# A change to a kernel

A Trainium2 kernel in raw Bass. Each change is traced through the code before it is run; then its result is given, and at the end why.

## The inputs

From the reference program:

~~~python
D_MODEL = 1024
BATCH = 1
SEQ = 2048
DEPTH = 1
CHUNK = 64
HEAD_DIM = 64
ROPE_THETA = 10000.0
EPS = 1e-6
MASK_VALUE = -1e30
BRANCH_W = D_MODEL // 2
N_BRANCH = 3
SWA_HEADS = BRANCH_W // HEAD_DIM
SWA_KV_HEADS = 2
SWA_WINDOW = 128
SWA_WIN_CHUNKS = SWA_WINDOW // CHUNK
DSA_HEADS = BRANCH_W // HEAD_DIM
IDX_HEADS = 4
IDX_DIM = 64
DSA_TOPK_MAX = 256
DSA_QBLOCK = 128
MEM_LEN = 256
MEM_HEADS = 4
MEM_HEAD_DIM = BRANCH_W // MEM_HEADS
A_Q = SWA_HEADS * HEAD_DIM
A_KV = SWA_KV_HEADS * HEAD_DIM
B_Q = DSA_HEADS * HEAD_DIM
B_KV = HEAD_DIM
B_QI = IDX_HEADS * IDX_DIM
B_KI = IDX_DIM
B_WI = IDX_HEADS
C_Q = MEM_HEADS * MEM_HEAD_DIM
GATE_COLS = N_BRANCH * D_MODEL
SPLIT_SIZES = (A_Q, A_KV, A_KV, BRANCH_W,
               B_Q, B_KV, B_KV, B_QI, B_KI, B_WI, BRANCH_W,
               C_Q, BRANCH_W,
               GATE_COLS)
IN_COLS = sum(SPLIT_SIZES)
kernel_name = "hybrid_swa_sink_dsa_memxattn_gated"
_drawn_inputs = setup_inputs
def setup_inputs(seed: int = 0) -> dict:
    key = jax.random.key(seed)
    ks = jax.random.split(key, 12)
    x = jax.random.normal(ks[0], (BATCH, SEQ, D_MODEL), jnp.float32)
    mem = jax.random.normal(ks[1], (BATCH, MEM_LEN, D_MODEL), jnp.float32)
    offsets = jax.random.randint(ks[2], (BATCH, 1), 0, 16, dtype=jnp.int32) * CHUNK
    positions = (jnp.arange(SEQ, dtype=jnp.int32)[None, :] + offsets).astype(jnp.int32)
    g_in = 1.0 + 0.02 * jax.random.normal(ks[3], (DEPTH, D_MODEL), jnp.float32)
    w_in = jax.random.normal(ks[4], (DEPTH, D_MODEL, IN_COLS), jnp.float32) * D_MODEL ** -0.5
    attn_sinks = 0.5 * jax.random.normal(ks[5], (DEPTH, SWA_HEADS), jnp.float32)
    g_mem = 1.0 + 0.02 * jax.random.normal(ks[6], (DEPTH, D_MODEL), jnp.float32)
    w_mem_kv = jax.random.normal(ks[7], (DEPTH, D_MODEL, 2 * BRANCH_W), jnp.float32) * D_MODEL ** -0.5
    w_branch = jax.random.normal(ks[8], (DEPTH, N_BRANCH, BRANCH_W, D_MODEL), jnp.float32) * BRANCH_W ** -0.5
    w_out = jax.random.normal(ks[9], (DEPTH, D_MODEL, D_MODEL), jnp.float32) * D_MODEL ** -0.5
    g_final = 1.0 + 0.02 * jax.random.normal(ks[10], (D_MODEL,), jnp.float32)
    return {'x': x, 'mem': mem, 'positions': positions, 'g_in': g_in, 'w_in': w_in,
            'attn_sinks': attn_sinks, 'g_mem': g_mem, 'w_mem_kv': w_mem_kv,
            'w_branch': w_branch, 'w_out': w_out, 'g_final': g_final}
def setup_inputs(seed=0):
    import zlib
    import numpy as np
    out = dict(_drawn_inputs(seed))
    spreads = {}
    factors = {'g_in': 8.0, 'attn_sinks': 8.0, 'g_mem': 8.0, 'g_final': 2.922}
    for name, (base, spread) in spreads.items():
        noise = np.random.default_rng([zlib.crc32(name.encode()), seed]).standard_normal(out[name].shape)
        drawn = base * np.exp(spread * noise) if base else spread * noise
        out[name] = __import__('jax').numpy.asarray(drawn.astype(out[name].dtype))
    for name, factor in factors.items():
        out[name] = (out[name] * factor).astype(out[name].dtype)
    return out
~~~

## The kernel

This version passes the check below. Parts that the changes do not touch are left out, as marked.

~~~python
from contextlib import ExitStack
import numpy as np
import concourse.bass as bass
from concourse import mybir
F32, F32R, I32 = mybir.dt.float32, mybir.dt.float32r, mybir.dt.int32
F16, I8, U8 = mybir.dt.float16, mybir.dt.int8, mybir.dt.uint8
ALU = mybir.AluOpType
ACT = mybir.ActivationFunctionType
AX = mybir.AxisListType
P = 128
D, SEQ, MEM = 1024, 2048, 256
KC = D // P
BW = D // 2
BC = BW // P
T = 512
NG = SEQ // T
NT = T // P
CHUNK, HD = 64, 64
TOPK = 256
EPS = 1e-6
# ... lines 21 to 27 stand in the diff
B_Q, B_KV, B_QI, B_KIW, B_Z = 1280, 1792, 1920, 2176, 2244
C_Q, C_Z, GATES = 2756, 3268, 3780
def admissible(g, tt):
    return max(TOPK, g * T + (tt + 1) * P)
def chunked(keys, most=1024):
    n = -(-keys // most)
    size = -(-keys // (n * 32)) * 32
    return [(c, min(size, keys - c)) for c in range(0, keys, size)]
class Step:
    def __init__(self, kind, role=None, source=None, src=None, which=None, branch=None, g=None, i=None,
# ... lines 38 to 44 stand in the diff
        self.moving, self.n_tok, self.first, self.keys, self.chunks, self.exps = moving, n_tok, first, keys, chunks, exps
# ... lines 46 to 55 stand in the diff
    def take(name, k=1):
        n[name] += k
        return n[name] - k
    def event(name):
        count[name] += 1
        return name, count[name]
    def unit(role, src, col, width=P, moving="h", n_tok=T, into=steps, **more):
        st = Step("unit", role=role, src=src, col=col, width=width, moving=moving,
                  n_tok=n_tok, wt=take("wt"), u=take("u"), **more)
        if role == "up":
            st.x = n["x"] - 2
            take("u")
# ... lines 68 to 85 left out
    def turned(specs, beside=(), counting=None):
        units = []
        for k in range(len(specs) + 2):
            if k >= 2 and units[k - 2].role in ("kv", "qi", "kiw", "q", "ak"):
                steps.append(Step("halve", unit=units[k - 2], k=units[k - 2].k, before=n["stacked"]))
            if k < len(specs):
                role, src, col, more = specs[k]
                units.append(unit(role, src, col, **more))
            elif beside:
                role, src, col, more = beside[k - len(specs)]
                unit(role, src, col, **more)
            if k >= 2:
                st = units[k - 2]
                banks = {"kv": 2, "qi": 4, "kiw": 1, "q": 2, "ak": 4}.get(st.role, 0)
                if banks:
                    steps.append(Step("restack", unit=st, tr=take("tr", banks), k=st.k))
                    n["stacked"] = n["tr"]
            if 1 <= k <= len(specs):
                st = units[k - 1]
                if st.role not in ("av", "mv"):
                    st.k = take("k")
                steps.append(Step("turn", unit=st, tr=take("tr")))
                if counting is not None:
                    select_bits(counting, PER_TURN)
    def prepare(source, g):
        steps.append(Step("prepare", source=source, g=g, used=n["pv"]))
    def finish(g):
# ... lines 113 to 127 stand in the diff
                last = min(PRODUCTS, first + upto - at)
                here.append((un, first, last))
                at += last - first
        return to
    def attention(branch, g, units, front, end, used=None):
        if branch == "b":
            items, keys = [(tt, p) for tt in range(NT) for p in range(4)], T * (g + 1)
        elif branch == "a":
            items, keys = [(th, p) for p in range(4) for th in range(2)], NT * 256
        else:
            items, keys = [(None, h) for h in range(4)], NT * 256
        group = Step("attention", branch=branch, g=g, slots=min(4, 3 * SEQ // keys), items=[], used=used)
        for tt, h in items:
            it = Step("item", tt=tt, h=h, pv=take("pv"), chunks=[], exps=[])
            it.i = len(group.items)
            it.keys = admissible(g, tt) if branch == "b" else keys
# ... lines 144 to 149 stand in the diff
                for c, size in chunked(it.keys, T):
                    it.chunks.append((e, c, size, take("s")))
                    s_freed.append(event("dve_s") if branch == "b" else ("p_exp", n["e"] + len(it.chunks)))
                for c, size in chunked(it.keys, 1024 if branch == "b" else T):
                    it.exps.append((e, c, size, take("e")))
            it.groups = -(-it.keys // (2 * P)) if branch == "b" else 2
            it.tr, it.p = take("tr", it.groups), take("p", it.groups)
            group.items.append(it)
            it.parts = counted(g, {"a": PER_A, "c": PER_C}[branch]) if branch != "b" else None
            if (branch, h) == ("b", 3) or (branch, tt) == ("a", 1) or branch == "c":
                it.scale = take("tr")
                take("norms")
        group.behind = 1
        places = [(-1, 0)] + [(it.i, j) for it in group.items for j in range(it.groups)] + [(len(items), 0)]
        group.woven = spread_over(units, places, front, end)
        steps.append(group)
    def counted(g, k):
        first = n["counted"]
        n["counted"] = min(first + k, SEARCHED)
        return range(first, n["counted"])
    def select_bits(g, k):
        steps.append(Step("count", g=g, parts=counted(g, k)))
    def branch_units(which, g, first, last):
        units = []
        for at in range(first, last):
            m, part = 2 * (at // 3), at % 3
            if part < 2:
                unit("gate", "w_in", GATES + which * D + (m + part) * P, m=m + part, into=units)
            else:
                unit("up", "w_branch", m * P, width=2 * P, moving="y", m=m, which=which, y=n["y"],
                     first=(which == 2), g=g, into=units)
        return units
# ... lines 182 to 194 left out
    for g in range(NG):
        n["counted"] = 0
        if g == 0:
            norm("x", g)
        z_c = gates_of(C_Z, g)
        turned([("kv", "w_in", B_KV, dict(g=g)),
                ("qi", "w_in", B_QI, dict(g=g, i=0)),
                ("qi", "w_in", B_QI + P, dict(g=g, i=1)),
                ("kiw", "w_in", B_KIW, dict(g=g, width=HD + 4))], beside=z_c[:2])
        if g:
            finish(g - 1)
        st = Step("index", g=g, keys=T * (g + 1), parts=[], tr=n["tr"])
        for tt in range(NT):
            for c, size in chunked(admissible(g, tt)):
                for h in range(4):
                    banks = []
                    for first, part in chunked(size, T):
                        banks.append((first, part, take("s")))
                        s_freed.append(event("act_s"))
                    st.parts.append((tt, h, c, size, banks, take("rel")))
# ... lines 215 to 221 stand in the diff
            select_bits(g, PER_UNIT)
        attention("c", g, branch_units(2, g, 0, 2), 12, 0, queries.used)
        split_y()
# ... lines 225 to 231 stand in the diff
        split_y()
        z_b = gates_of(B_Z, g)
        for role, src, col, more in z_b[:2]:
            unit(role, src, col, **more)
# ... lines 236 to 242 stand in the diff
            if st.role != "up":
                continue
            if st.m:
                steps.append(Step("split_m", g=g, m=st.m - 2, x=st.evac - 1))
# ... lines 247 to 251 left out
        if g + 1 < NG:
            norm("x", g + 1)
# ... lines 254 to 258 left out
def hybrid_block(nc, x, mem, positions, g_in, w_in, attn_sinks, g_mem, w_mem_kv, w_branch, w_out,
                 g_final, out):
    steps, units, pj_freed, s_freed, x_freed = order_of_work()
# ... lines 262 to 272 left out
    w_split = nc.dram_tensor("w_split", (each, P, 4 * BC * P), F32, kind="Internal").ap()
    ctx = ExitStack()
    with ctx:
        at = [(nc.sbuf_base + 63) // 64 * 64]
        def sb(name, shape, dt=F32, offset=None):
            size = int(np.prod(shape[1:])) * {U8: 1, I8: 1, F16: 2}.get(dt, 4)
            if offset is None:
                offset, at[0] = at[0], at[0] + (size + 31) // 32 * 32
            return nc.alloc_sbuf_tensor_at(name, shape, dt, offset=offset)
        def region(size):
            at[0] += size
            return at[0] - size
        def sem(name):
            return ctx.enter_context(nc.semaphore(name))
# ... lines 287 to 291 left out
        vS = sb("vS", [P, SEQ // P * 2 * HD], F32R)
# ... lines 293 to 299 left out
        rows = sb("rows", [P, NT, D], offset=score_at + 2 * SEQ * 4)
# ... lines 301 to 308 left out
        zs = sb("zs", [P, BC, T], offset=zs_at)
# ... lines 310 to 313 left out
        prob = sb("prob", [P, 3, SEQ], offset=p_at)
        xs = sb("xs", [P, NT, D], offset=p_at)
        squared = sb("squared", [P, D], offset=p_at + 16384)
        angles = sb("angles", [P, 4, NT, 32], offset=p_at + 20480)
        fT = sb("fT", [P, 2, T], offset=p_at)
        t1 = sb("t1", [P, T], offset=p_at + 4096)
        t2 = sb("t2", [P, T], offset=p_at + 6144)
        stack = sb("stack", [P, 2, 1024], F32R, offset=p_at + 8192)
        wkA = sb("wkA", [P, 2, P + T], F32R, offset=p_at + 16384)
        wv_early = sb("wv_early", [P, 3, 2, P], F32R, offset=p_at + 21504)
        pt_at = region(8192)
        ptH, ptL = (sb(n, [P, 2, T], F32R, offset=pt_at + o) for n, o in (("ptH", 0), ("ptL", 4096)))
        rel = sb("rel", [P, 2, 1024], offset=pt_at)
        sg = sb("sg", [P, 2, T])
        flags_at = region(5120)
        flags = sb("flags", [P, SEQ], F16, offset=flags_at)
        wkB = sb("wkB", [P, 2, P + T], F32R, offset=flags_at)
        wv_late = sb("wv_late", [P, 2, SEQ], F32R, offset=score_at)[:, :, admissible(NG - 1, 1):]
        wv_late = wv_late.rearrange("p b (a c) -> p b a c", c=P)
# ... lines 333 to 339 stand in the diff
        wi = sb("wi", [P, NT, 4])
        inv = sb("inv", [P, 32])
        posi, posf = sb("posi", [P, SEQ // P], I32), sb("posf", [P, SEQ // P])
# ... lines 343 to 354 left out
        assert at[0] <= nc.sbuf_usable_end, at[0]
        ang, turns, *folded = (angles[:, i, :, :] for i in range(4))
        def t1_heads(nh):
            return t1[:, 0:NT * nh * HD].rearrange("p (n c) -> p n c", c=HD)
# ... lines 359 to 362 left out
        def held(it, e=0):
            return prob[:, :, :].rearrange("p a c -> p (a c)")[:, it.first[e]:it.first[e] + it.keys]
        def width(it, j, branch):
            return min(T, 2 * it.keys - j * T) if branch == "b" else T
        def due(st, i):
# ... lines 368 to 374 stand in the diff
            return at, [min(t + 1, ticks - 1) for t in last]
        def ended(un, first, last):
            return [half for half in range(2) if first < 12 * half + 12 <= last and (half or un.role == "up")]
        def half_of(parts, j):
            return parts[j * len(parts) // 2:(j + 1) * len(parts) // 2]
        def paired(ap, n):
            return ap.unsqueeze(2).broadcast_to([P, ap.shape[1], n])
        def stack_view(which, nh):
            return stack[:, which, 0:NT * nh * P].rearrange("p (n a c) -> p n a c", a=2, c=HD)
        def twice(ap, n):
            return ap.unsqueeze(2).broadcast_to([P, n, 2, HD])
# ... lines 386 to 391 left out
        PJ = [ctx.enter_context(nc.psum_tensor(f"PJ{i}", [P, T], F32)) for i in range(2)]
        PV = ctx.enter_context(nc.psum_tensor("PV", [P, T], F32))
        TR = [ctx.enter_context(nc.psum_tensor(f"TR{i}", [P, T], F32)) for i in range(2)]
        SC = [ctx.enter_context(nc.psum_tensor(f"SC{i}", [P, T], F32)) for i in range(3)]
        names = """mem_rows_in x_in rows_in half_done small_in gfin_in raw_in0 raw_in1 pair_out0 pair_out1
            pair_in00 pair_in01 pair_in10 pair_in11 mem_out mem_in store
# ... lines 398 to 404 stand in the diff
        pair_in = [[S["pair_in00"], S["pair_in01"]], [S["pair_in10"], S["pair_in11"]]]
        block = ctx.enter_context(nc.Block())
        freed_by = {n: S[n] for n in ("act_pj", "dve_pj", "act_s", "dve_s", "p_exp", "pool_x")}
# ... lines 408 to 415 left out
        gates = [st for st in units if st.role == "gate"]
        norms = [st for st in steps if st.kind == "norm"]
        spreads = [it.scale for st in steps if st.kind == "attention" for it in st.items if it.scale is not None]
# ... lines 419 to 426 left out
        def _(sp):
# ... lines 428 to 442 left out
            def load_pair(wt):
                sp.wait_ge(pair_out[wt % 2], 16 * stores_before(wt))
                at = w_split[(wt - once) % each].rearrange("p (h n) -> p h n", h=2)
                for half, done in enumerate((S["half_done"], S["tile_done"])):
                    sp.wait_ge(done, wt - 1)
                    to = pairs[:, wt % 2, half].rearrange("p a c -> p (a c)").bitcast(F32)
                    sp.dma_start(to, at[:, half, :]).then_inc(pair_in[wt % 2][half], 16)
# ... lines 450 to 463 left out
            for st in steps:
                if st.kind == "prepare" and st.source == "x":
                    if st.g:
                        sp.wait_ge(S["dve_pv"], st.used)
# ... lines 468 to 479 left out
                elif st.kind == "load_rows":
                    sp.wait_ge(S["pool_x"], st.x)
                    sp.dma_start(rows[:, :, :], x_v[st.g]).then_inc(S["rows_in"], 16)
                    sp.dma_start(gfin[:, :], g_final.unsqueeze(0).broadcast_to([P, D])).then_inc(S["gfin_in"], 16)
                elif st.kind == "finish":
                    sp.wait_ge(S["out_ready"], st.g + 1)
                    sp.dma_start(out_v[st.g], rows[:, :, :]).then_inc(S["store"], 16)
# ... lines 487 to 491 left out
        def _(pe):
            def transposes(tr, blocks, parts=False):
                if tr >= 2:
                    pe.wait_ge(S["tr_free"], tr - 1)
                for at_col, src in blocks:
                    k, m = src.shape[0], int(np.prod(src.shape[1:]))
                    bank = TR[tr % 2][0:m, at_col:at_col + k]
# ... lines 499 to 503 left out
            def scores(it, branch, g, chunks=None):
                for e, c, size, s in it.chunks if chunks is None else [it.chunks[n] for n in chunks]:
                    wait_free(pe, s_freed, s, 3)
                    bank = SC[s % 3]
# ... lines 508 to 511 left out
                    for o in range(0, size if branch != "b" else 0, 256):
                        i = (c + o) // 256
                        if branch == "a":
# ... lines 515 to 519 left out
                            nc.tensor.matmul(bank[:, o:o + 256], lhs, wkA[:, kv, keys], start=False, stop=False)
                            last = nc.tensor.matmul(bank[:, o:o + 256], lhs, wkB[:, kv, keys], start=False, stop=True)
                        else:
                            tok = slice(i * P, (i + 1) * P)
                            qh, ql = qst[:, it.h, tok], qst[:, 4 + it.h, tok]
                            nc.tensor.matmul(bank[:, o:o + 256], qh, mKH[:, it.h, :], start=True, stop=False)
                            nc.tensor.matmul(bank[:, o:o + 256], qh, mKL[:, it.h, :], start=False, stop=False)
                            last = nc.tensor.matmul(bank[:, o:o + 256], ql, mKH[:, it.h, :], start=False, stop=True)
                    last.then_inc(S["s_full"], 1)
            def turned(it, branch, j):
# ... lines 530 to 534 left out
                else:
                    if j == 0:
                        pe.wait_ge(S["p_exp"], it.exps[-1][3] + 1)
                    order = [e * 2 + t for t in range(2) for e in range(2)] if branch == "a" else range(NT)
# ... lines 539 to 545 stand in the diff
                bank = PV
                end = j == it.groups - 1
                blocks = {"a": 2, "b": width(it, j, branch) // 256, "c": 1}[branch]
                for b in range(blocks):
                    if branch == "c":
                        vh, vl = mVH[:, j, it.h * P:(it.h + 1) * P], mVL[:, j, it.h * P:(it.h + 1) * P]
# ... lines 552 to 566 stand in the diff
                transposes(it.scale, [(i * P, spread_rden[:, i * P:(i + 1) * P]) for i in range(NT)])
            def projected(st, first, last):
                mH, mL = {"y": (ysH, ysL), "m": (mergedH, mergedL), "h": (hH, hL)}[st.moving]
                up = st.role == "up"
# ... lines 571 to 591 left out
            def beside(st, place):
                for un, first, last in st.woven.get(place, ()):
                    projected(un, first, last)
            pe.wait_ge(S["consts"], 1)
            for st in steps:
                if st.kind == "norm":
                    nt, tokens = source_rows(st)
                    pe.wait_ge(S["scaled"], norms.index(st) + 1)
# ... lines 600 to 629 left out
                elif st.kind == "attention":
# ... lines 631 to 634 left out
                    else:
                        pe.wait_ge(S["tr_free"], st.items[0].tr)
                    items, branch = st.items, st.branch
                    scores(items[0], branch, st.g)
                    beside(st, (-1, 0))
                    behind = []
                    for i, it in enumerate(items):
                        for j in range(it.groups):
                            turned(it, branch, j)
                            behind.append((it, j))
                            if len(behind) > st.behind:
                                done, group = behind.pop(0)
                                products(done, branch, group)
                            if i + 1 < len(items):
                                scores(items[i + 1], branch, st.g, [n for n, at in enumerate(due(st, i)[0]) if at == j])
# ... lines 650 to 658 stand in the diff
                        tt, half = divmod(j, 2)
                        transposes(st.tr + j, [(m * P, ob[:, 4 * half + m, tt * P:(tt + 1) * P]) for m in range(4)])
        @block.scalar
        def _(act):
            def split_hi(wt):
                un = units[wt]
# ... lines 665 to 669 left out
                nc.scalar.activation(hi_of(un), blocks_of(raw[wt % 2][:, :, :], un), ACT.Copy).then_inc(S["hi_ready"], 1)
# ... lines 671 to 681 left out
            def exps(it, branch, head=0):
                scale = (P if branch == "c" else HD) ** -0.5
                slot, sums = held(it, head), psum[:, it.norm % 2, :, :]
                if it.norm >= 2:
                    act.wait_ge(S["rden_ready"], it.norm - 1)
                if branch == "b":
# ... lines 688 to 690 left out
                    for i, (_, first, size, _) in enumerate(part for part in it.exps if part[0] == head):
                        part, col = slot[:, first:first + size], 2 * it.h + head
                        nc.scalar.activation(part, part, ACT.Exp, bias=low, scale=-1.0,
                                             accum_out=sums[:, i, col:col + 1]).then_inc(S["p_exp"], 1)
                else:
# ... lines 696 to 699 left out
                    for _, first, size, s in it.chunks:
                        for o in range(0, size, 256):
                            i = (first + o) // 256
                            last = nc.scalar.activation(slot[:, first + o:first + o + 256], SC[s % 3][:, o:o + 256], ACT.Exp,
                                                        bias=nmx[:, it.m % 2, i:i + 1], scale=scale,
                                                        accum_out=sums[:, 0, of + i:of + i + 1])
                        last.then_inc(S["p_exp"], 1)
            def turned_hi(it, branch, j):
                tr, p = it.tr + j, it.p + j
                act.wait_ge(S["tr_full"], tr + 1)
                if p >= 2:
                    act.wait_ge(S["pv_done"], p - 1)
                cols = slice(0, width(it, j, branch))
                nc.scalar.activation(ptH[:, p % 2, cols], TR[tr % 2][:, cols], ACT.Copy).then_inc(S["pt_hi"], 1)
            def signs_of(g, bits_done):
                for done in bits_done:
                    act.wait_ge(S["thr_ready"], 32 * g + done + 1)
                    for tt in range(2, NT):
                        keys = admissible(g, tt)
                        if n_signs[0]:
                            act.wait_ge(S["signed"], n_signs[0])
# ... lines 721 to 726 stand in the diff
                    act.wait_ge(S["tile_done"], st.wt + 1)
                if st.wt + 2 < split_end:
                    split_hi(st.wt + 2)
                bank = PJ[st.u % 2][0:min(st.width, P), 0:st.n_tok]
                if st.role in ("kv", "qi", "kiw", "q", "ak", "av", "mv"):
                    if st.f >= 2:
                        act.wait_ge(S["tr_full"], turns_of[st.f - 2] + 1)
                    nc.scalar.activation(staged(st)[0:st.width, 0:st.n_tok], bank, ACT.Copy).then_inc(S["act_pj"], 1)
                elif st.role in ("mk", "cq"):
                    hi = mKH[:, st.h, :] if st.role == "mk" else qst[:, st.i, :]
                    nc.scalar.activation(hi, bank, ACT.Copy).then_inc(S["act_pj"], 1)
                elif st.role == "z":
                    if st.y:
                        act.wait_ge(S["y_lo"], st.y)
                    nc.scalar.activation(zs[:, st.i, :], bank, ACT.Tanh, scale=0.5).then_inc(S["act_pj"], 1)
                elif st.role == "gate":
                    wait_free(act, x_freed, st.x)
                    nc.scalar.activation(sg[:, st.x % 2, :], bank, ACT.Tanh, scale=0.5).then_inc(S["act_pj"], 1)
                elif st.role == "out":
                    nc.scalar.activation(ob[:, st.m, :], bank, ACT.Copy).then_inc(S["act_pj"], 1)
            def beside(st, place):
                for un, _, last in st.woven.get(place, ()):
                    if last == PRODUCTS:
                        emptied(un)
# ... lines 751 to 754 left out
            for st in steps:
# ... lines 756 to 765 left out
                elif st.kind == "sines":
                    for i, table in enumerate((sin, cos)):
                        act.wait_ge(S["ang_ready"], 2 * st.g + i + 1)
                        nc.scalar.activation(table[:, :, :], folded[i], ACT.Sin).then_inc(S["sin_ready"], 1)
                elif st.kind == "norm":
                    nt = 2 if st.source == "mem" else NT
                    for k in range(KC):
                        act.wait_ge(S["tr_full"], st.tr + k + 1)
                        nc.scalar.activation(hH[:, k, 0:nt * P], TR[(st.tr + k) % 2][:, 0:nt * P], ACT.Copy,
                                             scale=gcol[:, 0 if st.source == "mem" else 1, k:k + 1]).then_inc(S["h_hi"], 1)
# ... lines 776 to 779 left out
                elif st.kind == "halve":
                    un = st.unit
                    act.wait_ge(S["roped"], st.k + 1)
                    if st.k:
                        act.wait_ge(S["tr_full"], st.before)
# ... lines 785 to 790 left out
                elif st.kind == "index":
                    beside(st, -1)
                    for place, (tt, h, c, size, banks, n) in enumerate(st.parts):
                        if n >= 2:
                            act.wait_ge(S["rel_used"], n - 1)
                        for first, part, s in banks:
                            act.wait_ge(S["s_full"], s + 1)
                            nc.scalar.activation(rel[:, n % 2, first:first + part], SC[s % 3][:, 0:part], ACT.Relu).then_inc(S["act_s"], 1)
                        beside(st, place)
                elif st.kind == "count":
                    signs_of(st.g, st.parts)
                elif st.kind == "attention":
                    items, branch = st.items, st.branch
                    heads = range(2 if branch == "b" else 1)
                    for head in heads:
                        exps(items[0], branch, head)
                    beside(st, (-1, 0))
# ... lines 808 to 813 stand in the diff
                                        exps(items[i + 1], branch, head)
# ... lines 815 to 820 stand in the diff
                    for k in range(BC):
                        nc.scalar.activation(ysH[:, k, :], zs[:, k, :], ACT.Copy, scale=0.5).then_inc(S["y_hi"], 1)
                elif st.kind == "split_m":
                    act.wait_ge(S["pool_x"], st.x)
                    for m in range(st.m, st.m + 2):
                        nc.scalar.activation(mergedH[:, m, :], merged[:, m, :], ACT.Copy, scale=0.5).then_inc(S["m_hi"], 1)
                elif st.kind == "finish":
                    act.wait_ge(S["tr_free"], st.tr + 2 * NT)
                    squares(NT, rows)
# ... lines 830 to 832 left out
        def _(pool):
# ... lines 834 to 843 left out
            def added(st, halves=(0, 1)):
                if 1 in halves and st.wt + 2 < split_end:
                    split_lo(st.wt + 2)
                if st.role == "up" and not st.first:
                    for half in halves:
                        pool.wait_ge(S["dve_pj"], st.used + half)
                        sum_m = merged[:, st.m + half, :]
                        nc.gpsimd.tensor_tensor(sum_m, sum_m, sg[:, (st.x + half) % 2, :], ALU.add).then_inc(S["pool_x"], 1)
            def beside(st, place):
                for un, first, last in st.woven.get(place, ()):
                    added(un, ended(un, first, last))
            def spread(it, branch):
                pool.wait_ge(S["rden_ready"], it.norm + 1)
                if it.norm:
                    pool.wait_ge(S["tr_full"], spreads[it.norm - 1] + 1)
# ... lines 859 to 869 left out
            link(nc.gpsimd.affine_select(out=made[:, :], in_=made[:, :], compare_op=ALU.not_equal, fill=1.0,
                                         base=0, pattern=[[-1, P]], channel_multiplier=1))
# ... lines 872 to 885 left out
            for st in steps:
# ... lines 887 to 899 left out
                elif st.kind == "halve":
# ... lines 901 to 904 left out
                    if un.role in ("q", "kiw"):
                        last = nc.gpsimd.tensor_tensor(stack_view(0, nh)[:, :, 1, :], t1_heads(nh), hi[:, :, 0, :], ALU.subtract)
                    else:
                        last = nc.gpsimd.tensor_tensor(stack_view(1, nh), twice(t1_heads(nh), NT * nh), hi, ALU.subtract)
                    last.then_inc(S["stack_lo"], 1)
        @block.vector
        def _(dve):
# ... lines 912 to 916 left out
            TT, TS, STT = nc.vector.tensor_tensor, nc.vector.tensor_scalar, nc.vector.scalar_tensor_tensor
            n_root, n_squares = [0], [0]
            def inverse_rms(tiles):
# ... lines 920 to 923 left out
                TS(v, ssq[:, 0:tiles], 1.0 / D, EPS, ALU.mult, ALU.add).then_inc(S["var_ready"], 1)
# ... lines 925 to 933 left out
            def tables(g):
                full, parts = 2 * np.pi, []
# ... lines 936 to 942 left out
                for i in range(2):
# ... lines 944 to 950 left out
                    TS(folded[i], folded[i], 3.1415925, -3.1415925, ALU.min, ALU.max).then_inc(S["ang_ready"], 1)
            def rope(un, tr, k):
                bank = TR[tr % 2]
# ... lines 954 to 959 left out
                if un.role == "kv":
                    parts = vS[:, un.g * T:(un.g + 1) * T].rearrange("p (t a c) -> p t a c", t=NT, a=2)
# ... lines 962 to 978 left out
                TT(a[:, :, 1, :], a[:, :, 1, :], b[:, :, 1, :], ALU.add).then_inc(S["roped"], 1)
# ... lines 980 to 982 left out
            def window_values(un, tr):
                dve.wait_ge(S["tr_full"], tr + 1)
                if un.role == "av":
                    src = TR[tr % 2][:, :].rearrange("p (n a c) -> p n a c", a=2, c=HD)
                    parts = [(src[:, 0:2], wv_early[:, 1:3]), (src[:, 2:4], wv_late[:, :])]
                    parts = [(values, to[:, :, :, 0:HD], to[:, :, :, HD:P]) for values, to in parts]
                else:
                    hi, lo = (m[:, :, un.h * P:(un.h + 1) * P] for m in (mVH, mVL))
                    parts = [(TR[tr % 2][:, 0:MEM].rearrange("p (n c) -> p n c", c=P), hi, lo)]
# ... lines 992 to 995 left out
            def masked(it, n):
# ... lines 997 to 1001 left out
                nc.vector.tensor_tensor_reduce(held(it, e)[:, c:c + size], SC[s % 3][:, 0:size], score[:, it.tt, c:c + size],
                                               -HD ** -0.5, low[:, 1 - i:2 - i] if c else -LOWEST,
                                               ALU.add, ALU.min, low[:, i:i + 1]).then_inc(S["dve_s"], 1)
            def maxima(it, branch):
# ... lines 1006 to 1010 left out
                if branch == "a":
                    two = nmx[:, a, :].rearrange("p (e t) -> p e t", e=2)
                    link(STT(two, two, -HD ** -0.5, paired(nsink[:, 2 * it.h:2 * it.h + 2], 2), ALU.mult, ALU.min))
                    TT(snk[:, a, :].rearrange("p (e t) -> p e t", e=2), two, paired(sink[:, 2 * it.h:2 * it.h + 2], 2),
                       ALU.add).then_inc(S["p_sub"], 1)
# ... lines 1016 to 1028 left out
            def turned_lo(it, branch, j):
# ... lines 1030 to 1032 left out
                TT(ptL[:, p % 2, cols], TR[tr % 2][:, cols], ptH[:, p % 2, cols].bitcast(F32), ALU.subtract).then_inc(S["tr_free"], 1)
            def scaled(it, branch):
                dve.wait_ge(S["tr_full"], it.scale + 1)
                if it.pv:
                    dve.wait_ge(S["dve_pv"], it.pv - 1)
                bank = TR[it.scale % 2][:, :]
                if branch == "b":
                    z, bank = zs[:, :, it.tt * P:(it.tt + 1) * P], bank.rearrange("p (a c) -> p a c", a=4)
                else:
                    z = zs[:, it.h, :]
                TT(z, bank, z, ALU.mult).then_inc(S["tr_free"], 1)
            def gated(it, branch):
                dve.wait_ge(S["pv_done"], it.p + it.groups)
                if it.scale is not None:
                    dve.wait_ge(S["tr_free"], it.scale + 1)
                bank = PV
                if branch == "c":
# ... lines 1050 to 1059 stand in the diff
                    last = TT(z, y, z, ALU.mult)
                last.then_inc(S["dve_pv"], 1)
            def emptied(st, halves=(0, 1)):
                if st.role == "up":
                    for half in halves:
# ... lines 1065 to 1069 left out
                        STT(merged[:, st.m + half, :] if st.first else gate, gate, 1.0, PJ[(st.u + half) % 2][:, :],
                            ALU.add, ALU.mult).then_inc(S["dve_pj"], 1)
                elif st.role in ("mk", "cq", "z") and halves:
                    dve.wait_ge(S["act_pj"], st.evac)
                    bank = PJ[st.u % 2][:, 0:st.n_tok]
                    if st.role == "z":
                        ins = STT(zs[:, st.i, :], zs[:, st.i, :], 1.0, bank, ALU.add, ALU.mult)
# ... lines 1077 to 1100 left out
            def signed(g, bit):
                dve.wait_ge(S["signed"], 64 * g + 2 * (32 - bit))
                link(TT(gi[:, 2:], cnt[:, 2:], limit[:, 2:], ALU.is_le))
                settled(slice(2, NT), bit)
            def threshold(g, bits_done):
                for done in bits_done:
# ... lines 1107 to 1112 left out
                    tried(slice(2, NT), bit).then_inc(S["thr_ready"], 1)
# ... lines 1114 to 1163 left out
            for st in steps:
# ... lines 1165 to 1179 left out
                elif st.kind == "turn":
                    un = st.unit
                    if un.role == "kv":
                        dve.wait_ge(S["sin_ready"], 2 * un.g + 2)
# ... lines 1184 to 1234 left out
                elif st.kind == "attention":
                    items, branch = st.items, st.branch
                    def beside(it, j):
                        if branch != "b":
                            threshold(st.g, half_of(it.parts, j))
                        elif it.tt + 1 < NT and it.h < 3:
                            if j == 0:
                                select(st.g, it.tt + 1, 2 * it.h)
                            if j == it.groups - 1:
                                select(st.g, it.tt + 1, 2 * it.h + 1)
# ... lines 1245 to 1250 left out
                    for i, it in enumerate(items):
                        for j in range(it.groups):
                            turned_lo(it, branch, j)
                            if j == st.behind - 1 and i:
                                gated(items[i - 1], branch)
                            if j == 0 and it.scale is not None:
                                reciprocals(it, branch)
                            if branch == "b":
                                beside(it, j)
                            if i + 1 < len(items):
                                here = [n for n, at in enumerate(due(st, i)[0]) if at == j]
                                if branch == "b":
                                    for n in here:
                                        masked(items[i + 1], n)
                                elif here:
                                    maxima(items[i + 1], branch)
                            if branch != "b":
                                beside(it, j)
                            aside(st, (i, j))
                        if it.scale is not None:
                            scaled(it, branch)
                    if branch == "a":
# ... lines 1273 to 1280 stand in the diff
                        last = STT(ysL[:, k, :], zs[:, k, :], 0.5, ysH[:, k, :].bitcast(F32), ALU.mult, ALU.subtract)
                    last.then_inc(S["y_lo"], 1)
                elif st.kind == "split_m":
                    for m in range(st.m, st.m + 2):
                        dve.wait_ge(S["m_hi"], st.g * KC + m + 1)
                        STT(mergedL[:, m, :], merged[:, m, :], 0.5, mergedH[:, m, :].bitcast(F32), ALU.mult, ALU.subtract).then_inc(S["m_lo"], 1)
                elif st.kind == "finish":
                    dve.wait_ge(S["rows_in"], 16 * (st.g + 1))
                    for j in range(2 * NT):
                        tt, half = divmod(j, 2)
                        dve.wait_ge(S["tr_full"], st.tr + j + 1)
                        row = rows[:, tt, half * T:(half + 1) * T]
                        TT(row, TR[(st.tr + j) % 2][:, :], row, ALU.add).then_inc(S["tr_free"], 1)
                    inverse_rms(NT)
                    dve.wait_ge(S["gfin_in"], 16 * (st.g + 1))
                    for t in range(NT):
                        last = STT(rows[:, t, :], rows[:, t, :], rstd[:, t:t + 1], gfin[:, :], ALU.mult, ALU.mult)
# ... lines 1298 to 1315 left out
~~~

## The check

Each version is built for the chip and then run in the instruction-level simulator with its race detector on. The run must end, and the outputs must be finite and agree with the reference within bounds. A version can fail by a data race, a semaphore race, a deadlock, NaN or inf, wrong values, a read of memory that it has not written, or a refusal by the build. The simulator fills memory that was never written with NaN and refuses most reads of bytes that still belong to an earlier tile. The race detector takes semaphore waits and drains, with what follows from them, as order. Queue order serves between TensorE's matmuls and transposes, except in the row-tile case below; on another engine it does not order a compute instruction's write after an earlier compute instruction's read, whatever the distance. It also counts as data races, when nothing orders them, two engines on one PSUM bank and 32-partition quadrant, reads included; two matmuls from different row tiles of one tiling mode into one bank and quadrant; and two Pool instructions in which different Q7 cores both read or both write the same 16 partitions, the cores being counted from each operand's start partition. A wait on an engine's compute instruction covers its earlier compute instructions. Most reads of SBUF or PSUM bytes last written under another tensor's name are refused, padding included.

## Change 1, to the kernel above

~~~diff
--- before.py
+++ after.py
@@ -21,7 +21,7 @@
 THETA = 10000.0
 MASKED = -1e30
 LOWEST = -3.4028234663852886e38
-PER_UNIT, PER_C, PER_TURN, PER_A = 2, 1, 1, 2
+PER_UNIT, PER_C, PER_TURN, PER_A = 1, 1, 1, 2
 SEARCHED = 32
 PRODUCTS = 24
 A_Q, A_K, A_V, A_Z = 0, 512, 640, 768
@@ -38,7 +38,7 @@
                  h=None, m=None, tt=None, col=None, width=None, moving=None, n_tok=None,
                  first=None, keys=None, chunks=None, exps=None, groups=None, items=None, parts=None, unit=None,
                  wt=None, u=None, evac=None, used=None, f=None, x=None, y=None, k=None, a=None, tr=None,
-                 p=None, pv=None, scale=None, norm=None, before=None, slots=None, behind=None, woven=None):
+                 p=None, pv=None, scale=None, norm=None, before=None, slots=None, behind=None, woven=None, read=None):
         self.kind = kind
         self.role, self.source, self.src, self.which, self.branch, self.g = role, source, src, which, branch, g
         self.i, self.h, self.m, self.tt, self.col, self.width = i, h, m, tt, col, width
@@ -46,10 +46,10 @@
         self.groups, self.items, self.parts, self.unit, self.wt, self.u = groups, items, parts, unit, wt, u
         self.evac, self.used, self.f, self.x, self.y, self.k, self.a = evac, used, f, x, y, k, a
         self.tr, self.p, self.pv, self.before, self.slots, self.behind = tr, p, pv, before, slots, behind
-        self.scale, self.norm, self.woven = scale, norm, woven
+        self.scale, self.norm, self.woven, self.read = scale, norm, woven, read
 def order_of_work():
     steps, every = [], []
-    n = dict(wt=0, u=0, tr=0, s=0, f=0, x=0, k=0, a=0, e=0, m=0, y=0, rel=0, p=0, pv=0, stacked=0, counted=0, norms=0)
+    n = dict(wt=0, u=0, tr=0, s=0, f=0, x=0, k=0, a=0, e=0, m=0, y=0, rel=0, p=0, pv=0, read=0, stacked=0, counted=0, norms=0)
     count = dict(act_pj=0, dve_pj=0, act_s=0, dve_s=0, pool_x=0)
     pj_freed, s_freed, x_freed = [], [], []
     last_out = None
@@ -113,15 +113,10 @@
         steps.append(Step("finish", g=g, tr=take("tr", 2 * NT), y=last_out.y, evac=last_out.evac))
     def norm(source, g):
         steps.append(Step("norm", source=source, g=g, tr=take("tr", KC)))
-    def spread_over(units, places, front=0, end=0):
+    def spread_over(units, places, front, end):
         total, at, to = PRODUCTS * len(units), 0, {}
         for i, place in enumerate(places):
-            if i == 0:
-                upto = front
-            elif i == len(places) - 1:
-                upto = total
-            else:
-                upto = front + (total - front - end) * i // (len(places) - 2)
+            upto = total if i == len(places) - 1 else front + (total - front - end) * i // (len(places) - 2)
             here = to.setdefault(place, [])
             while at < upto:
                 un, first = units[at // PRODUCTS], at % PRODUCTS
@@ -144,6 +139,7 @@
             heads = 2 if branch == "b" else 1
             it.a = take("a", heads)
             it.m = take("m") if branch != "b" else None
+            it.read = take("read") if branch == "b" else None
             it.norm = n["norms"]
             it.first = [(it.i * heads + e) % group.slots * keys for e in range(heads)]
             for e in range(heads):
@@ -215,7 +211,7 @@
         beside = []
         for role, src, col, more in z_c[2:]:
             unit(role, src, col, into=beside, **more)
-        st.woven = spread_over(beside, range(-1, len(st.parts) + 1), PRODUCTS // 2)
+        st.woven = spread_over(beside, range(-1, len(st.parts) + 1), PRODUCTS, 0)
         steps.append(st)
         for i in range(4):
             queries = unit("cq", "w_in", C_Q + i * P, i=i)
@@ -225,7 +221,7 @@
         z_a = gates_of(A_Z, g)
         for role, src, col, more in z_a[:2]:
             unit(role, src, col, **more)
-            select_bits(g, 1)
+            select_bits(g, PER_UNIT)
         turned([("ak", "w_in", A_K, dict(g=g)), ("av", "w_in", A_V, dict(g=g))]
                + [("q", "w_in", A_Q + i * P, dict(g=g, i=i)) for i in range(4)], beside=z_a[2:], counting=g)
         attention("a", g, branch_units(2, g, 2, 12) + branch_units(0, g, 0, 2), 24, 12)
@@ -236,7 +232,7 @@
         select_bits(g, SEARCHED)
         steps.append(Step("select", g=g))
         turned([("q", "w_in", B_Q + i * P, dict(g=g, i=i)) for i in range(4)], beside=z_b[2:])
-        attention("b", g, branch_units(0, g, 2, 12) + branch_units(1, g, 0, 2), 24, 12)
+        attention("b", g, branch_units(0, g, 2, 12) + branch_units(1, g, 0, 2), 24, 48)
         split_y()
         for st in branch_units(1, g, 2, 12):
             steps.append(st)
@@ -333,7 +329,9 @@
         above_at = region(SEQ)
         above = sb("above", [P, SEQ], U8, offset=above_at)
         made = sb("made", [P, P], offset=above_at)
-        signs = sb("signs", [P, SEQ], I8)
+        signs_at = region(SEQ)
+        signs = sb("signs", [P, SEQ], I8, offset=signs_at)
+        lower = sb("lower", [P, 256], offset=signs_at)
         cos, sin = sb("cos", [P, NT, 32]), sb("sin", [P, NT, 32])
         wmask = sb("wmask", [P, 2, 256], F32R)
         identR = sb("identR", [P, P], F32R)
@@ -368,7 +366,7 @@
             ticks, after = st.items[i].groups, st.items[i + 1].chunks
             if st.branch != "b":
                 return [0 for _ in after], [ticks - 1]
-            at = [n * ticks // len(after) for n in range(len(after))]
+            at = [n * ticks // (len(after) + 2) for n in range(len(after))]
             if st.slots < 4:
                 at = [max(at[n], min(ticks - 1, (c + size - 1) // (2 * P)) if e else 0) for n, (e, c, size, _) in enumerate(after)]
             last = [max(t for t, (e, *_) in zip(at, after) if e == head) for head in range(2)]
@@ -398,7 +396,7 @@
             hi_ready lo_ready tile_done act_pj dve_pj dve_pv tr_full tr_free s_full act_s dve_s
             pv_done stack_hi stack_lo roped rel_used pool_x y_hi y_lo m_hi m_lo p_sub p_exp rden_ready rden_spread
             pt_hi h_hi squared var_ready rooted scaled out_ready consts dve_step pool_step
-            sin_ready ang_ready thr_ready signed""".split()
+            sin_ready ang_ready thr_ready signed lower_out pv_read""".split()
         S = {n: sem(n) for n in names}
         raw_in = [S["raw_in0"], S["raw_in1"]]
         pair_out = [S["pair_out0"], S["pair_out1"]]
@@ -539,7 +537,9 @@
                     blocks = [held(it)[:, i * 256 + j * P:i * 256 + (j + 1) * P] for i in order]
                 transposes(it.tr + j, [(i * P, src) for i, src in enumerate(blocks)])
             def products(it, branch, j):
-                if j == 0 and it.pv:
+                if j == 0 and branch == "b" and it.i:
+                    pe.wait_ge(S["pv_read"], it.read)
+                elif j == 0 and it.pv:
                     pe.wait_ge(S["dve_pv"], it.pv)
                 pe.wait_ge(S["tr_free"], it.tr + j + 1)
                 H, L = ptH[:, (it.p + j) % 2, :], ptL[:, (it.p + j) % 2, :]
@@ -552,15 +552,16 @@
                         col, p = slice(0, T), slice(0, T)
                     elif branch == "b":
                         base, col, p = (2 * j + b) * P, slice(0, 256), slice(b * 256, (b + 1) * 256)
-                        vh, vl = vS[:, base:base + HD], vS[:, base + HD:base + P]
+                        vhl, vh = vS[:, base:base + P], vS[:, base:base + HD]
                     else:
                         col = p = slice(b * 256, (b + 1) * 256)
                         vh, vl = window_value(2 * it.tt + b + j, it.h // 2)
                     last_block = end and (branch != "b" or b == blocks - 1)
-                    for i, (v, pr) in enumerate(((vh, H), (vl, H), (vh, L))):
-                        last = nc.tensor.matmul(bank[0:P if branch == "c" else HD, col], v, pr[:, p],
+                    pairs_of = ((vhl, H), (vh, L)) if branch == "b" else ((vh, H), (vl, H), (vh, L))
+                    for i, (v, pr) in enumerate(pairs_of):
+                        last = nc.tensor.matmul(bank[0:v.shape[1], col], v, pr[:, p],
                                                 start=(j == 0 and b == 0 and i == 0),
-                                                stop=(last_block and i == 2), skip_group_check=True)
+                                                stop=(last_block and i == len(pairs_of) - 1), skip_group_check=True)
                 last.then_inc(S["pv_done"], 1)
             def spread(it):
                 pe.wait_ge(S["rden_spread"], it.norm + 1)
@@ -650,9 +651,9 @@
                             beside(st, (i, j))
                         if it.scale is not None:
                             spread(it)
-                    beside(st, (len(items), 0))
                     for done, group in behind:
                         products(done, branch, group)
+                    beside(st, (len(items), 0))
                 elif st.kind == "finish":
                     pe.wait_ge(S["act_pj"], st.evac)
                     for j in range(2 * NT):
@@ -721,6 +722,10 @@
                         n_signs[0] += 1
                         nc.scalar.activation(signs[:, 0:keys], score[:, tt, 0:keys], ACT.Sign, bias=thr.bitcast(F32)[:, tt:tt + 1],
                                              scale=-1.0, accum_out=cnt[:, tt:tt + 1]).then_inc(S["signed"], 1)
+            def lowered(it):
+                act.wait_ge(S["pv_done"], it.p + it.groups)
+                act.wait_ge(S["dve_pv"], it.pv)
+                nc.scalar.activation(lower[0:HD, :], PV[HD:P, 0:256], ACT.Copy).then_inc(S["lower_out"], 1)
             n_signs = [0]
             def emptied(st):
                 if st.role != "up":
@@ -808,6 +813,8 @@
                     for i, it in enumerate(items):
                         for j in range(it.groups):
                             turned_hi(it, branch, j)
+                            if branch == "b" and j == st.behind - 1 and i:
+                                lowered(items[i - 1])
                             if i + 1 < len(items):
                                 for head, at in enumerate(due(st, i)[1]):
                                     if at == j:
@@ -815,6 +822,8 @@
                             if it.parts is not None:
                                 signs_of(st.g, half_of(it.parts, j))
                             beside(st, (i, j))
+                    if branch == "b":
+                        lowered(items[-1])
                     beside(st, (len(items), 0))
                 elif st.kind == "split_y":
                     act.wait_ge(S["dve_pv"], st.used)
@@ -1050,10 +1059,14 @@
                     z = zs[:, it.h, :]
                     TT(z, bank[:, :], z, ALU.mult).then_inc(S["dve_pv"], 1)
                     return
+                if branch == "b":
+                    dve.wait_ge(S["lower_out"], it.read + 1)
+                    TT(lower[0:HD, :], bank[0:HD, 0:256], lower[0:HD, :], ALU.add).then_inc(S["pv_read"], 1)
+                    dve.wait_ge(S["pv_read"], it.read + 1)
                 for e in range(2):
                     rows = slice(HD * e, HD * e + HD)
                     if branch == "b":
-                        z, y = zs[rows, it.h, it.tt * P:(it.tt + 1) * P], bank[0:HD, e * P:(e + 1) * P]
+                        z, y = zs[rows, it.h, it.tt * P:(it.tt + 1) * P], lower[0:HD, e * P:(e + 1) * P]
                     else:
                         z = zs[rows, it.h, it.tt * 256:it.tt * 256 + 256].rearrange("p (t c) -> p t c", t=2)
                         y = bank[0:HD, :].rearrange("p (t n c) -> p t n c", t=2, n=2)[:, :, e, :]
@@ -1273,8 +1286,8 @@
                         nc.vector.tensor_copy(ckA[:, :, :], wkA[:, :, T + CHUNK:T + P].bitcast(F32))
                         nc.vector.tensor_copy(ckB[:, :, :], wkB[:, :, T + CHUNK:T + P].bitcast(F32))
                         nc.vector.tensor_copy(cv[:, :, :], wv_late[:, 1, :, :].bitcast(F32))
+                    gated(items[-1], branch)
                     aside(st, (len(items), 0))
-                    gated(items[-1], branch)
                 elif st.kind == "split_y":
                     for k in range(BC):
                         dve.wait_ge(S["y_hi"], st.y * BC + k + 1)
~~~

### Trace

1. The hunks, in order.
- `PER_UNIT` goes from 2 to 1, so fewer threshold bits are searched per unit.
- `Step` gains `read`, and `n` gains `read=0`.
- `spread_over` merges its first case into the formula; `front` and `end` lose their defaults.
- `it.read` numbers the branch-b items.
- The index step's front goes from 12 to 24 products; `select_bits(g, 1)` becomes `PER_UNIT`; branch b's `end` goes from 12 to 48.
- `signs` moves to a named region and `lower` [P, 256] fp32 aliases it.
- `due` divides by `len(after) + 2`.
- Semaphores `lower_out` and `pv_read` are new.
- `products` waits on `pv_read` for b and does hi and lo values in one matmul over 128 output partitions of PV.
- The last products and the last `gated` move ahead of `beside` / `aside`.
- ACT gains `lowered`; DVE `gated` for b adds the halves into `lower`, then multiplies from `lower`.

2. Bit counts. `counted` clips at `SEARCHED`, and `select_bits(g, SEARCHED)` before `Step("select")` takes the rest. Fewer bits early leaves 32 in total. All engines take their ranges from the same steps, so the values agree.

3. `spread_over` at i = 0 gives `front + x * 0 // ...` = front, as before. The last place still gives total. For b there are 12 units, total 288, front 24, end 48: the item places rise from 24 towards 240, and the last place takes the rest. With g = 0 the item places are 4*(1+1+2+2) = 24, so there are 26 places and divisor 24. Nothing is lost. The index step's units pass through the same function, with nonnegative remainder. Closed.

4. Could earlier scores in `due` overwrite probabilities still to be transposed? For g = 0..2, `slots` is 4 and item i+1 uses the two slots of item i-1, already transposed. For g = 3, keys is 2048 and slots is 3, so head 1 of item i+1 lands on head 0 of item i. With it.keys = 1664 the chunks are 416 wide and there are 7 ticks. Raw `at` is 0,0,1,2,2,3,4,4. The head-1 entries are then raised by `(c + size - 1) // (2 * P)` = 1,3,4,6, giving 2,3,4,6. Chunk 0..415 goes at tick 2, after groups 0 and 1 were transposed; chunk 1248..1663 goes at tick 6. The order stays rising, so the s numbers match on PE and DVE. At a crossing to 1792 keys the bound gives 1,3,5,6, also safe. The max against the bound closes this.

5. Can the earlier scores lock up? For two ticks and one chunk per head, `at` becomes [0, 0] and `last` is [1, 1]. PE issues both scores at j = 0, DVE masks both at j = 0, and ACT exponentiates at j = 1. Even if masking head 1 needed the exps of head 0, ACT reaches them after `turned_hi` of j = 1, which needs PE's transposes into a bank freed before and `pv_done` of the last products of i-1, which PE issues ahead of the scores. The lines of `masked` that set its waits are left out, so this part rests on the printed order alone.

6. The matmul. `vhl = vS[:, base:base + P]` is 128 columns: hi in the first 64, lo in the last. With H it puts vh·H in PV[0:64] and vl·H in PV[64:128]. `(vh, L)` adds to PV[0:64]. The start flag is on the first matmul with j = 0, b = 0, i = 0, which spans all four quadrants and 128 partitions, so bits in both halves are cleared once. The sum of halves equals the old three products. Values agree.

7. PV reuse. Item r waits `pv_read >= r`, the increment of item r-1's add. That add follows `dve.wait_ge(S["lower_out"], it.read + 1)`, so ACT's read of PV[64:128] is also done. The first item of each b attention uses `dve_pv >= it.pv`. PE, ACT and DVE are never in the bank together. Closed by these two waits.

8. `lower` reuse. `lowered` waits `dve_pv >= it.pv`, meaning all earlier items' multiplies, so ACT does not overwrite a value being read. The alias `signs` is written by ACT in the next group only after `thr_ready`, which DVE issues after its branch-b work. Every read of `lower` comes after ACT wrote those 64 rows and 256 columns under the name `lower`. 1024 bytes fit the 2048-byte region.

9. Cycle test, item i, j = 0. PE: transposes of i, then the last products of i-1 (they need `tr_free` of i-1, already given), with `pv_done`. ACT: `turned_hi`, then `lowered(i-1)`, needing `pv_done` and `dve_pv` of items before i-1, done at the previous item. DVE: `turned_lo`, `gated(i-1)`, needing `lower_out`. No engine is behind another's later step. At the end PE does the products before `beside`, ACT does `lowered` before `beside`, and DVE does `scaled`, then `gated`, then `aside`. Also consistent.

10. Operand legality. ACT: in PV[64:128], out lower[0:64], 64 partitions with one input. The DVE add: `bank[0:HD, 0:256]` in PSUM and `lower[0:HD, :]` in SBUF, one PSUM input, legal. The own-engine wait on `pv_read` covers the read-after-write of `lower`.

11. Now the multiply `TT(z, y, z, ALU.mult)` in the loop over e. Before, y was `bank[0:HD, e * P:(e + 1) * P]`, in PSUM, so z was the only SBUF input. Now y is `lower[0:HD, ...]` in SBUF at start partition 0.
- e = 0: rows = 0:64, z starts at 0, y at 0. Fine.
- e = 1: rows = 64:128, z = `zs[64:128, it.h, ...]` starts at partition 64, y starts at 0.

Does the hardware path take two SBUF inputs from different partitions? The Trainium skill's VectorE page says that the compiler back end compares the start partitions of a `tensor_tensor`'s SBUF inputs and refuses the instruction with NCC_IBIR297 when they differ. `zs` is allocated by `sb`, and `lower` too, so both are SBUF. No printed branch avoids it: branch c returns early, a keeps PSUM, and b runs e = 1 for every item, first at g = 0, tt = 0, h = 0. The add in step 10 has only one SBUF input and escapes.

12. The same page also describes a hang when such an instruction is followed by an unheld one reading the same quadrant, but that would need the kernel to be built first.

13. Weighing. Counts, PV order, `lower` order and the sums hold on the printed lines. The e = 1 multiply is on every schedule and is met at build time, before any simulation. The forecast is a refusal by the build over the two SBUF inputs starting at partitions 0 and 64. The residual doubt is whether that check is applied to this build; without it the version looks right.

Verdict before the run: the build refuses it (chance of passing: 7 in 100).

### Result

The version passed the check. It also gave the right result on a Trainium2 chip.

## Why change 1 passed

A near version failed with a data race:

~~~text
RaceCondition: Single-core race (core 0)
WRITE(above_92) without proper synchronization with prior op READ(total_94) which is DVE instruction #667, but this WRITE is only synchronized with DVE instructions through #666.
Prior Instruction I-24627 : DVE TensorTensor wait:S[pv_read]>=4 out=[dt.float32@zs_72_set+1536:[[2048, 64], [1, 128]]] in=[dt.float32@total_94_set:[[256, 64], [1, 128]], dt.float32@zs_72_set+1536:[[2048, 64], [1, 128]]] op=AluOpType.mult 
[cut]
~~~

From that version to this one:

~~~diff
--- before.py
+++ after.py
@@ -330,5 +330,4 @@
         above = sb("above", [P, SEQ], U8, offset=above_at)
         made = sb("made", [P, P], offset=above_at)
-        total = sb("total", [P, 256], offset=above_at)
         signs_at = region(SEQ)
         signs = sb("signs", [P, SEQ], I8, offset=signs_at)
@@ -726,4 +725,5 @@
             def lowered(it):
                 act.wait_ge(S["pv_done"], it.p + it.groups)
+                act.wait_ge(S["dve_pv"], it.pv)
                 nc.scalar.activation(lower[0:HD, :], PV[HD:P, 0:256], ACT.Copy).then_inc(S["lower_out"], 1)
             n_signs = [0]
@@ -1062,10 +1062,10 @@
                 if branch == "b":
                     dve.wait_ge(S["lower_out"], it.read + 1)
-                    TT(total[0:HD, :], bank[0:HD, 0:256], lower[0:HD, :], ALU.add).then_inc(S["pv_read"], 1)
+                    TT(lower[0:HD, :], bank[0:HD, 0:256], lower[0:HD, :], ALU.add).then_inc(S["pv_read"], 1)
                     dve.wait_ge(S["pv_read"], it.read + 1)
                 for e in range(2):
                     rows = slice(HD * e, HD * e + HD)
                     if branch == "b":
-                        z, y = zs[rows, it.h, it.tt * P:(it.tt + 1) * P], total[0:HD, e * P:(e + 1) * P]
+                        z, y = zs[rows, it.h, it.tt * P:(it.tt + 1) * P], lower[0:HD, e * P:(e + 1) * P]
                     else:
                         z = zs[rows, it.h, it.tt * 256:it.tt * 256 + 256].rearrange("p (t c) -> p t c", t=2)
~~~

The easiest place to break is the scratch that the multiplies read. The rule is the checker's: on an engine other than TensorE, queue order does not order a compute instruction's write after an earlier compute instruction's read.

In the near version the add wrote `total`, placed at `above_at`. The message names the multiply waiting `pv_read` >= 4: offset 1536 is h = 3, tt = 0, and it starts at partition 0, so e = 0. A later write of `above` was synchronized only through DVE #666, one short of this read at #667. The writer is cut from the message; the `select` work that `beside` issues for the next tile is likely, and its body is not printed.

This version has no `total`. The add goes in place into `lower`, over `signs`. Now the multiplies read what ACT's next copy overwrites, and `pv_read` fires before them. `act.wait_ge(S["dve_pv"], it.pv)` in `lowered` covers them, since `dve_pv` rises on the e = 1 multiply. DVE's next add follows through `lower_out`. At entry, `signed`, then `tr_free`, then `pv_done` order the last `signs` writes before the first copy. In the next group `thr_ready` orders `signs` after the multiplies. Dropping only the `dve_pv` wait was not run.

The trace in hindsight. The forecast was wrong. Step 11 found a real feature, `TT(z, y, z, ALU.mult)` with y at partition 0 and z at 64, and made it the ground for forecasting a refusal. The Trainium skill does say that the compiler back end refuses such a `tensor_tensor` with NCC_IBIR297; the result disagrees, for the version was built and ran correctly on a chip. That this check runs in this build was assumed, and step 13 admitted the doubt yet left the version only 7 chances in 100.

Step 12 put the hang aside without applying the page's model. The e = 1 multiply writes SBUF from partition 64, so a next Vector instruction writing SBUF from partition 0 is held, which ends the exposure. The printed whole-tile writes start there; the left-out neighbours cannot be checked.

Step 8 named the line that mattered, but treated the `signs` alias only towards the next group and left out the entry side. The counts in steps 3 to 5 stand on recount.

To carry over. When a PSUM operand of a multiply moves to SBUF scratch aliased to another buffer, check that each next writer is ordered after the last reader, by a wait that covers that reader or an explicit drain, and not only after the add before it. For two SBUF inputs in different quadrants, apply the skill's held-and-hang model.
